# A change to a kernel

A Trainium2 kernel in Tile. Each change is traced through the code before it is run; then its result is given, and at the end why.

## The inputs

From the reference program:

~~~python
D_MODEL = 1024
BATCH = 1
SEQ = 512
DEPTH = 2
GRID_W = 64
CTX_LEN = 256
N_EVEN = (DEPTH + 1) // 2
N_ODD = DEPTH // 2
D_FF = 2816
N_MOD = 9
EPS = 1e-6
NEG_INF = -1e30
GM_CHUNK = 128
GM_GROUPS = 4
GM_WIDTH = D_MODEL // 2
GM_GROUP_CH = GM_WIDTH // GM_GROUPS
HEAD_DIM = 64
N_Q_HEADS = (D_MODEL // 2) // HEAD_DIM
N_KV_HEADS = 2
Q_PER_KV = N_Q_HEADS // N_KV_HEADS
WINDOW = 128
ATT_BLOCK = 128
ROPE_BASE = 10000.0
Q_WIDTH = N_Q_HEADS * HEAD_DIM
KV_WIDTH = N_KV_HEADS * HEAD_DIM
KV_START = 2 * GM_WIDTH + Q_WIDTH
EVEN_IN = KV_START + 2 * KV_WIDTH
EVEN_MIX = GM_WIDTH + Q_WIDTH
RNN_WIDTH = D_MODEL
RG_HEADS = 4
RG_BLOCK = RNN_WIDTH // RG_HEADS
CONV_W = 4
CONV_LEFT = 1
RG_C = 8.0
ODD_IN = 2 * RNN_WIDTH
kernel_name = "hybrid_gmlp_swa_rglru_prefix_dit"
_drawn_inputs = setup_inputs
def setup_inputs(seed: int = 0) -> dict:
    key = jax.random.key(seed)
    ks = jax.random.split(key, 32)
    f32 = jnp.float32
    n = lambda k, s, sc: jax.random.normal(k, s, f32) * sc
    a_init = jax.random.uniform(ks[25], (N_ODD, 2, RNN_WIDTH), f32, 0.9, 0.999)
    return {
        "x": n(ks[0], (BATCH, SEQ, D_MODEL), 1.0),
        "c": n(ks[1], (BATCH, D_MODEL), 1.0),
        "ctx": n(ks[2], (BATCH, CTX_LEN, D_MODEL), 1.0),
        "c_ctx": n(ks[3], (D_MODEL,), 1.0),
        "ada_w": n(ks[4], (DEPTH, D_MODEL, N_MOD * D_MODEL), 0.5 * D_MODEL ** -0.5),
        "ada_b": n(ks[5], (DEPTH, N_MOD * D_MODEL), 0.02),
        "norm_g": 1.0 + n(ks[6], (DEPTH, 3, D_MODEL), 0.02),
        "ffn_w_gate": n(ks[7], (DEPTH, 2, D_MODEL, D_FF), D_MODEL ** -0.5),
        "ffn_w_up": n(ks[8], (DEPTH, 2, D_MODEL, D_FF), D_MODEL ** -0.5),
        "ffn_w_down": n(ks[9], (DEPTH, 2, D_FF, D_MODEL), D_FF ** -0.5),
        "ev_w_in": n(ks[10], (N_EVEN, D_MODEL, EVEN_IN), D_MODEL ** -0.5),
        "ev_w_out": n(ks[11], (N_EVEN, EVEN_MIX, D_MODEL), EVEN_MIX ** -0.5),
        "gm_norm_g": 1.0 + n(ks[12], (N_EVEN, GM_WIDTH), 0.02),
        "gm_ws": n(ks[13], (N_EVEN, GM_GROUPS, GM_CHUNK, GM_CHUNK), GM_CHUNK ** -0.5),
        "gm_bs": 1.0 + n(ks[14], (N_EVEN, GM_GROUPS, GM_CHUNK), 0.02),
        "attn_sink": n(ks[15], (N_EVEN, N_Q_HEADS), 1.0),
        "od_w_in": n(ks[16], (N_ODD, D_MODEL, ODD_IN), D_MODEL ** -0.5),
        "od_w_out": n(ks[17], (N_ODD, RNN_WIDTH, D_MODEL), RNN_WIDTH ** -0.5),
        "conv_w": n(ks[18], (N_ODD, CONV_W, RNN_WIDTH), CONV_W ** -0.5),
        "conv_b": n(ks[19], (N_ODD, RNN_WIDTH), 0.02),
        "rg_wa": n(ks[20], (N_ODD, 2, RG_HEADS, RG_BLOCK, RG_BLOCK), RG_BLOCK ** -0.5),
        "rg_ba": n(ks[21], (N_ODD, 2, RNN_WIDTH), 0.02),
        "rg_wx": n(ks[22], (N_ODD, 2, RG_HEADS, RG_BLOCK, RG_BLOCK), RG_BLOCK ** -0.5),
        "rg_bx": n(ks[23], (N_ODD, 2, RNN_WIDTH), 0.02),
        "rg_lambda": jnp.log(a_init) - jnp.log1p(-a_init),
        "final_norm_g": 1.0 + n(ks[24], (D_MODEL,), 0.02),
    }
def setup_inputs(seed=0):
    import zlib
    import numpy as np
    out = dict(_drawn_inputs(seed))
    spreads = {}
    factors = {'norm_g': 4.906,
     'gm_norm_g': 25.884,
     'gm_bs': 28.88,
     'attn_sink': 8.0,
     'conv_b': 9.182,
     'rg_ba': 46.929,
     'rg_bx': 33.872,
     'final_norm_g': 8.032}
    for name, (base, spread) in spreads.items():
        noise = np.random.default_rng([zlib.crc32(name.encode()), seed]).standard_normal(out[name].shape)
        drawn = base * np.exp(spread * noise) if base else spread * noise
        out[name] = __import__('jax').numpy.asarray(drawn.astype(out[name].dtype))
    for name, factor in factors.items():
        out[name] = (out[name] * factor).astype(out[name].dtype)
    return out
~~~

## The kernel

This version passes the check below. Parts that the changes do not touch are left out, as marked.

~~~python
import heapq
import itertools
import math
from contextlib import ExitStack
import numpy as np
import concourse.bass as bass
import concourse.tile as tile
from concourse import mybir
from concourse._compat import with_exitstack
F32 = mybir.dt.float32
F32R = mybir.dt.float32r
BF16 = mybir.dt.bfloat16
# ... lines 13 to 15 left out
PSUM = bass.MemoryType.PSUM
# ... lines 17 to 20 left out
NCTX = 256
NX = 512
NT = NCTX + NX
# ... lines 24 to 26 left out
TA, TB = (0, 384), (384, 768)
# ... lines 28 to 59 left out
class Clock:
# ... lines 61 to 63 left out
        self.seq = itertools.count()
    def at(self, dt, fn):
        heapq.heappush(self.heap, (self.t + dt, next(self.seq), fn))
    def tick(self):
        while self.heap and self.heap[0][0] <= self.t:
            heapq.heappop(self.heap)[2]()
@with_exitstack
def hybrid_kernel(ctx: ExitStack, tc: tile.TileContext, a: dict, out: bass.AP):
    nc = tc.nc
    pe, act, dve, pool, sp = nc.tensor, nc.scalar, nc.vector, nc.gpsimd, nc.sync
    clk = Clock()
    const = ctx.enter_context(tc.tile_pool(name="const", bufs=1))
    xp = ctx.enter_context(tc.tile_pool(name="xp", bufs=2))
    hp = ctx.enter_context(tc.tile_pool(name="hp", bufs=1))
# ... lines 78 to 86 stand in the diff
    def mm(o, w, x, start, stop, passes=1, again=False):
        pe.matmul(o, w, x, start=start, stop=stop, skip_group_check=again)
        n = 1
        for s in x.shape[1:]:
            n *= s
        clk.t += max(n, 230) / 2.4 + 13.5 if passes == 1 else passes * max(n, 128) / 2.4 + 2.5
    def mm3(o, w, x, start, stop, again=False):
        mm(o, w[0], x[0], start, False, again=again)
        mm(o, w[0], x[1], False, False, again=again)
        mm(o, w[1], x[0], False, stop, again=again)
        clk.tick()
    def split(hi, lo, src, src_hi=None):
        act.activation(hi, src if src_hi is None else src_hi, AF.Copy)
        dve.tensor_tensor(lo, src, hi.bitcast(F32), op=ALU.subtract)
# ... lines 101 to 103 left out
    def rsqrt(v, y, n, scale, where, e=pool):
        s = const.tile([128, 12], F32, tag="rs_" + where, name="rs_" + where)
        m, q = s[:, 0:n], s[:, 4:4 + n]
        dve.tensor_scalar(m, v, scale, EPS, op0=ALU.mult, op1=ALU.add)
        dve.tensor_scalar(q.bitcast(U32), m.bitcast(U32), 1, None, op0=ALU.logical_shift_right)
        dve.tensor_scalar(y.bitcast(U32), q.bitcast(U32), -1.0, float(0x5F3759DF), op0=ALU.mult, op1=ALU.add)
        for _ in range(3):
# ... lines 111 to 118 left out
    def gelu2(dst, x, n):
        t = temp("gelu")[:, 0:n]
        act.activation(t, x, AF.Square)
        dve.scalar_tensor_tensor(t, t, 1.0 / 0.044715, x, op0=ALU.add, op1=ALU.mult)
        act.activation(t, t, AF.Tanh, scale=0.044715 * math.sqrt(2.0 / math.pi))
        dve.scalar_tensor_tensor(dst, t, 1.0, x, op0=ALU.add, op1=ALU.mult)
    order = []
    def slot(name="w"):
        return wp.tile([128, 1024], F32R, tag="w", name=name)
    class Chunk:
# ... lines 129 to 134 left out
        def load(self):
            self.raw = rp.tile([128, 2048], F32, tag="raw", name="raw")
            view = self.raw[:, :self.nk * self.nc].rearrange("p (k c) -> p k c", k=self.nk)
            for dst, src in self.parts:
                sp.dma_start(out=dst(view), in_=src)
        def prep(self):
            n = self.nk * self.nc // 512
            tiles = []
            for i in range(n + 1):
                if i < n:
                    stream["used"] += 1
                    tiles.append(slot())
                    act.activation(tiles[i][:, 0:512], self.raw[:, i * 512:i * 512 + 512], AF.Copy)
                if i > 0:
                    t = tiles[i - 1]
                    dve.tensor_tensor(t[:, 512:1024], self.raw[:, i * 512 - 512:i * 512], t[:, 0:512].bitcast(F32), op=ALU.subtract)
                    self.made[i - 1] = t
                self.wants = i + 1 < n
                if i < n:
                    yield
        def w(self, k, c0, c1):
            p, o = divmod(k * self.nc, 512)
            return self.made[p][:, o + c0:o + c1], self.made[p][:, 512 + o + c0:512 + o + c1]
    class Seven(Chunk):
        step = SEVEN_STEP
        def prep(self):
            v = self.raw.rearrange("p (k c) -> p k c", k=8)
            a11, a21, a12, a22 = v[:, 0:4, 0:128], v[:, 0:4, 128:256], v[:, 4:8, 0:128], v[:, 4:8, 128:256]
            s3 = temp("s3").rearrange("p (k c) -> p k c", k=4)
            src = {7: s3, 1: a11, 6: a11, 5: a21, 2: a12, 4: a22, 3: a12}
            def halves_of(key):
                return [self.made_[key][:, o:o + 512].rearrange("p (k c) -> p k c", k=4) for o in (0, 512)]
            def low(key):
                h, l = halves_of(key)
                dve.tensor_tensor(l, src[key], h.bitcast(F32), op=ALU.subtract)
# ... lines 170 to 176 stand in the diff
                    dve.tensor_tensor(s3, a11, a21, op=ALU.add)
                elif key == 6:
                    dve.tensor_tensor(a21, a21, a22, op=ALU.add)
                    low(before)
                    before = None
                    dve.tensor_tensor(a11, a21, a11, op=ALU.add)
                elif key == 3:
                    dve.tensor_tensor(a12, a11, a12, op=ALU.add)
                act.activation(halves_of(key)[0], src[key], AF.Copy)
                if before is not None:
                    low(before)
                before = key
                self.wants = key != 3
                yield
# ... lines 191 to 196 left out
    def step():
# ... lines 198 to 204 left out
        if next(stream["job"], "over") == "over":
# ... lines 206 to 209 left out
    def beat():
        stream["beating"] = step()
        if stream["beating"]:
            clk.at(order[min(stream["prepped"], len(order) - 1)].step, beat)
    def pump():
        load_ahead()
        if not stream["beating"]:
            stream["beating"] = True
            clk.at(0.0, beat)
# ... lines 219 to 222 left out
    def need(c, key=None):
        load_ahead()
        while (order.index(c) >= stream["prepped"]) if key is None else (key not in c.made):
            assert step(), f"a chunk is used before it is there {stream} {order.index(c)}"
    def cols(src, c0, n):
        return [(lambda v: v, src[:, c0:c0 + n].rearrange("(k p) c -> p k c", p=128))]
    ffn_plan = {}
    for l in range(2):
        for j in range(2):
# ... lines 232 to 246 left out
            if l == 0:
# ... lines 248 to 250 left out
                for i in range(2):
                    cq.append(Chunk(8, 256, [
                        ((lambda v, q=q: v[:, :, q * 64:(q + 1) * 64]),
                         w[:, 1024 + h * 64:1024 + h * 64 + 64].rearrange("(k p) c -> p k c", p=128))
                        for q, h in enumerate((2 * i, 4 + 2 * i, 2 * i + 1, 5 + 2 * i))
# ... lines 256 to 288 left out
    sp.dma_start(out=ident, in_=a["k_ident"])
    rows = []
    def row_load(name, *parts):
        t = temp(name)
        r = 0
        for src, l, n in parts:
            ap = a[src] if l is None else a[src][l:l + 1]
# ... lines 296 to 300 left out
    def columns(*which):
        for i in which:
            t, n, v = rows[i]
            ps = bank()
# ... lines 305 to 307 left out
    ada_stack = ctx.enter_context(ExitStack())
    adap = ada_stack.enter_context(tc.tile_pool(name="adap", bufs=2))
    start = ExitStack()
    sap = start.enter_context(tc.tile_pool(name="start", bufs=4))
    first_w = []
    first_left = [(cc, m) for cc in range(4) for m in (1, 0)]
    def first_load():
        if first_left:
            cc, m = first_left.pop(0)
            w = sap.tile([128, 8, 256], F32, tag="w", name="fw")
            for k in range(0, 8, 4):
                sp.dma_start(out=w[:, k:k + 4], in_=a["ada_w"][0, k * 128:k * 128 + 512, m * 1024 + cc * 256:m * 1024 + cc * 256 + 256]
# ... lines 320 to 324 left out
    stage = []
    def stage_load(i):
        stage.append(wp.tile([128, 1024], F32, tag="w", name="stage"))
        src = a["ctx"][0] if i < 2 else a["x"][0, NCTX * (i // 2 - 1):]
        sp.dma_start(out=stage[i], in_=src[i % 2 * 128:i % 2 * 128 + 128])
    for i in range(3):
        stage_load(i)
    first_load()
    first_load()
    for i in range(3, 6):
        stage_load(i)
    first_load()
    first_load()
# ... lines 338 to 351 stand in the diff
    ada_load(0)
    ada_load(1)
    quarters = adap.tile([128, 128], F32, name="quarters", bufs=1)
    dve.tensor_reduce(quarters[:, 0:32], ident.rearrange("p (q c) -> p c q", q=4), axis=mybir.AxisListType.X, op=ALU.add)
    dve.tensor_copy(quarters[:, 32:128].rearrange("p (q c) -> p q c", q=3), quarters[:, 0:32].unsqueeze(1).to_broadcast([128, 3, 32]))
    columns(0)
    cs = adap.tile([128, 8, 32], F32, name="cs", bufs=1)
    dve.memset(cs, 0.0)
    for v in range(2):
        act.activation(cs[:, :, v], rows[0][2][:, 8 * v:8 * v + 8], AF.Silu)
    row_load("a", ("ada_b", 0, 72), ("norm_g", None, 48))
    row_load("c", ("rg_ba", None, 16), ("rg_bx", None, 16), ("rg_lambda", None, 16))
    row_load("b", ("ada_b", 1, 72), ("conv_w", None, 32), ("conv_b", None, 8))
# ... lines 365 to 371 left out
    mods_done = {}
    def with_bias(l, m, kt, src, v0=0, v1=2):
        dve.tensor_tensor(
            mods[l][:, m, kt:kt + 2, v0:v1], src,
            adab[l][:, m * 8 + kt:m * 8 + kt + 2].unsqueeze(2).to_broadcast([128, 2, v1 - v0]), op=ALU.add)
        mods_done[l, m] = mods_done.get((l, m), 0) + 1
    def ada_jobs():
        late = []
        def finish(l, m, nv, red):
            ps = bank()
            mm(ps[:, 0:32 * nv], quarters, red.rearrange("p c v j -> p (c v j)"), True, True, 4)
            src = ps[:, 0:32 * nv].rearrange("p (c v t q) -> p c t v q", c=4, v=nv, t=2)
            for q in range(4):
                r = slice(32 * q, 32 * q + 32)
                dve.tensor_tensor(
                    mods[l][r, m].rearrange("p (c t) v -> p c t v", t=2)[:, :, :, 0:nv], src[r, :, :, :, q],
                    adab[l][r, m * 8:m * 8 + 8].rearrange("p (c t) -> p c t", t=2).unsqueeze(3).to_broadcast([32, 4, 2, nv]), op=ALU.add)
            mods_done[l, m] = 4
        for i, ((l, m, cc), h) in enumerate(ada_halves):
            ada_load(i + 1)
# ... lines 392 to 423 stand in the diff
    def ada_event():
# ... lines 425 to 431 stand in the diff
        return mods[l][:, m]
    H = ([hp.tile([128, NT], F32R, name=f"hhi{k}") for k in range(DK)],
         [hp.tile([128, NT], F32R, name=f"hlo{k}") for k in range(DK)])
    kept = {}
    def saved(l, j):
        if (l, j) not in kept:
            kept[l, j] = dp.tile([128, 8, NT], F32, name=f"kept{l}{j}")
        return kept[l, j]
    class Norm:
        def __init__(self, l, j, c0, c1):
            self.l, self.j, self.c0, self.c1 = l, j, c0, c1
            self.n = c1 - c0
            self.which = f"{c0 // 384}"
# ... lines 445 to 448 left out
        def add(self, k):
            x = X[k // 4][:, k % 4, self.c0:self.c1]
            if self.j != 1 and (self.l, self.j // 2) in SEVEN:
                clk.at(1500.0, lambda: sp.dma_start(out=saved(self.l, self.j // 2)[:, k, self.c0:self.c1], in_=x))
            if k == 0:
                self.ssq = (const.tile([128, 384], F32, tag="ssq", name="ssq") if self.c1 < NT else temp("ssq"))[:, :self.n]
                act.activation(self.ssq, x, AF.Square)
            else:
                t = temp("sq")[:, :self.n]
# ... lines 458 to 464 left out
        def stats(self):
            nt = self.n // 128
            ps = bank()
            for i in range(nt):
                mm(ps[:, i:i + 1], self.ssq[:, i * 128:(i + 1) * 128], ones[:, 0:1], True, True, 4)
# ... lines 470 to 478 left out
        def spread(self):
            self.rb = bank()
            for i in range(self.n // 128):
                mm(self.rb[:, i * 128:(i + 1) * 128], self.r[:, i:i + 1].to_broadcast([128, 128]), ident, True, True, 4)
        def apply(self, k):
            h = self.h[k] = temp("h")[:, :self.n]
            for s, e, v in segs(self.c0, self.c1):
                o = slice(s - self.c0, e - self.c0)
                dve.scalar_tensor_tensor(h[:, o], X[k // 4][:, k % 4, s:e], self.A[:, k, v:v + 1], self.rb[:, o], op0=ALU.mult, op1=ALU.mult)
                act.activation(H[0][k][:, s:e], h[:, o], AF.Identity, bias=self.B[:, k, v:v + 1])
        def halve(self, k):
            h = self.h.pop(k)
            for s, e, v in segs(self.c0, self.c1):
                o = slice(s - self.c0, e - self.c0)
                dve.scalar_tensor_tensor(H[1][k][:, s:e], h[:, o], self.B[:, k, v:v + 1], H[0][k][:, s:e].bitcast(F32),
                                         op0=ALU.add, op1=ALU.subtract)
            self.left -= 1
            if not self.left and self.c1 == NT:
                bg["on"] = not bg["hold"]
        def run(self, after=2500.0):
            self.left = DK
            self.flush()
            clk.at(after, self._stats)
        def _stats(self):
            self.stats()
            self.prep_mod()
            clk.at(3600.0, self._spread)
        def _spread(self):
            self.spread()
            for k in range(DK):
                clk.at(200.0 + 1100.0 * k, lambda k=k: self.apply(k))
                clk.at(1250.0 + 1100.0 * k, lambda k=k: self.halve(k))
    def ready(c1, norms):
        for nrm in norms:
            while nrm.c0 < c1 and nrm.left:
                clk.t = max(clk.t, clk.heap[0][0])
                clk.tick()
# ... lines 516 to 519 left out
    def update(d, c0, c1, ps, g):
        for s, e, v in segs(c0, c1):
            x = X[d // 4][:, d % 4, s:e]
            dve.scalar_tensor_tensor(x, ps[:, s - c0:e - c0], g[:, d, v:v + 1], x, op0=ALU.mult, op1=ALU.add)
    def ffn(l, j, halves, before, nxt, reserve=(), pre={}):
        hi, lo = H
# ... lines 526 to 529 left out
        after = []
        with tc.tile_pool(name=f"ffn{l}{j}", bufs=4) as fp:
            def gate_up(p, spans, G):
# ... lines 533 to 535 left out
                for c0, c1 in spans:
# ... lines 537 to 540 left out
                    for f in (p, p + 1):
                        o = (f - p) * 128
                        made = (c0, f, 0) in pre
                        pg, pu = (pre[c0, f, i] if made else bank("pgu") for i in range(2))
                        for ps, w in ((pg, wg), (pu, wu)):
                            for k in range(0 if made else DK):
                                mm3(ps[:, 0:n], w.w(k, o, o + 128), (hi[k][:, c0:c1], lo[k][:, c0:c1]), k == 0, k == DK - 1)
                            if ps is pg:
                                s = temp("silu")[:, 0:n]
                                act.activation(s, pg[:, 0:n], AF.Silu)
                        g = temp("g")[:, 0:n]
                        dve.tensor_tensor(g, pu[:, 0:n], s, op=ALU.mult)
                        split(G[f][0][:, c0:c1], G[f][1][:, c0:c1], g)
            def down(f0, ng, G, w, c, d, c0, c1):
                if state["gate"] is None:
                    state["gate"] = gates(l, 2 + 6 * j, 0.5)
                ps = bank("pd")
                for f in range(ng):
                    mm3(ps[:, 0:c1 - c0], w.w(f, d * 128, d * 128 + 128),
                        (G[f0 + f][0][:, c0:c1], G[f0 + f][1][:, c0:c1]), f == 0, f == ng - 1)
                if saving and f0 < 18:
                    v = 1 if c1 <= NCTX else 0
                    t = temp("add")[:, 0:c1 - c0]
                    act.activation(t, ps[:, 0:c1 - c0], AF.Copy, scale=state["gate"][:, 4 * c + d, v:v + 1])
                    pool.dma_start(out=saved(l, j)[:, 4 * c + d, c0:c1], in_=t, accum_op=ALU.add)
                else:
                    update(4 * c + d, c0, c1, ps, state["gate"])
            L, R = slice(0, 384), slice(384, 768)
            saving = (l, j) in SEVEN
            F, forms = {}, []
            def whole(t, k, c):
                dve.tensor_tensor(t, hi[k][:, c].bitcast(F32), lo[k][:, c].bitcast(F32), op=ALU.add)
            def form(k):
# ... lines 574 to 577 left out
                p, q, r = (temp("form")[:, 0:384] for _ in range(3))
                whole(p, k, L)
                whole(q, k, R)
                whole(r, k + 4, R)
                dve.tensor_tensor(p, p, q, op=ALU.subtract)
                dve.tensor_tensor(q, q, r, op=ALU.subtract)
# ... lines 584 to 587 left out
            def last_form(k):
                p, q = (temp("form")[:, 0:384] for _ in range(2))
                whole(p, k + 4, L)
                dve.tensor_tensor(q, F[2][0][:, k].bitcast(F32), F[2][1][:, k].bitcast(F32), op=ALU.add)
                dve.tensor_tensor(p, p, q, op=ALU.subtract)
                split(hi[k][:, R], lo[k][:, R], p)
            def plan_forms(fn, apart):
# ... lines 595 to 598 left out
                        forms.remove(job)
                        job()
                for i, job in enumerate(jobs):
                    clk.at(apart * i, lambda job=job: run(job))
            def flush_forms():
                while forms:
                    forms.pop(0)()
            def operand(key, k):
                if key in (1, 2, 3):
                    kk, c = {1: (k, L), 2: (k + 4, L), 3: (k + 4, R)}[key]
                elif key == 4:
                    kk, c = k, R
                else:
# ... lines 612 to 621 stand in the diff
                    if key == 5 and "last" not in F:
                        F["last"] = True
# ... lines 624 to 652 stand in the diff
                    dve.tensor_tensor(t, src, t, op=ALU.mult)
                    split(G[p + f][0][:, c], G[p + f][1][:, c], t)
                seven(gu[p][0], gate)
                seven(gu[p][1], up)
            spans = [(0, NCTX), (NCTX, NT)] if saving else wide
            if saving:
                F3 = fp.tile([128, 8, 384], F32R, name="form3", bufs=1)
            for gi, (f0, ng, dn) in enumerate(steps):
                G = {f: (fp.tile([128, NT], F32R, tag="ghi", name="ghi"), fp.tile([128, NT], F32R, tag="glo", name="glo"))
                     for f in range(f0, f0 + ng)}
# ... lines 663 to 668 stand in the diff
                        done(*gu[p])
                    for c in range(2):
                        need(dn[c])
                        for d in range(4):
                            for c0, c1 in spans:
                                down(f0, ng, G, dn[c], c, d, c0, c1)
                        done(dn[c])
                    continue
# ... lines 677 to 682 stand in the diff
                        for d in range(8):
                            sp.dma_start(out=X[d // 4][:, d % 4, c0:c1], in_=saved(l, j)[:, d, c0:c1])
                else:
                    for p in (f0, f0 + 2):
                        gate_up(p, wide, G)
                        done(*gu[p])
                bg["on"] = False
                stream.update(reserve)
                for c0, c1 in halves:
                    end = c1 == c_hi
                    nrm = nxt(c0, c1)
                    after.append(nrm)
                    for c in range(2):
# ... lines 696 to 703 left out
    def project_out(chunks, halves, gate, nxt):
        after = [nxt(*h) for h in halves]
        for ti, i in ((0, 0), (0, 1), (1, 0), (0, 2), (0, 3), (1, 1), (1, 2), (1, 3)):
# ... lines 707 to 709 left out
            for d in range(2):
                ps = bank("po")
                for k in range(DK):
                    mm3(ps[:, 0:c1 - c0], ch.w(k, d * 128, d * 128 + 128),
                        (H[0][k][:, c0:c1], H[1][k][:, c0:c1]), k == 0, k == DK - 1)
                update(2 * i + d, c0, c1, ps, gate)
# ... lines 716 to 721 left out
    def even_mixer(before):
        hi, lo = H
        xd = dp.tile([128, 8, NT], F32, name="xd")
        with ExitStack() as es:
            ep = es.enter_context(tc.tile_pool(name="even", bufs=1))
            trp = es.enter_context(tc.tile_pool(name="even_tr", bufs=1))
            def tr(tag, bufs):
                return trp.tile([128, 512], F32R, tag=tag, name=tag, bufs=bufs)
            sinkb = ep.tile([128, 8], F32, name="sinkb")
            sp.dma_start(out=sinkb, in_=a["attn_sink"][0].partition_broadcast(128))
            sink8 = ep.tile([128, 8], F32, name="sink8")
            dve.tensor_scalar(sink8, sinkb, 1.0 / SCALE, None, op0=ALU.mult)
            pm = temp("pm")
            sp.dma_start(out=pm[:, 0:128], in_=a["k_perm"])
            sp.dma_start(out=pm[:, 128:384], in_=a["k_masks"].rearrange("p m n -> p (m n)"))
            perm = ep.tile([128, 128], F32R, name="perm")
            act.copy(perm, pm[:, 0:128])
            masks = ep.tile([128, 2, 128], BF16, name="masks")
            act.copy(masks.rearrange("p m n -> p (m n)"), pm[:, 128:384])
            identb = ep.tile([128, 128], BF16, name="identb")
            act.copy(identb, ident)
            gm = ep.tile([128, 4], F32, name="gm")
            sp.dma_start(out=gm, in_=a["gm_norm_g"][0].rearrange("(g p) -> p g", p=128))
            bsB = ep.tile([128, 512], F32, name="bsB")
            sp.dma_start(out=bsB, in_=a["gm_bs"][0].rearrange("g p -> (g p)").partition_broadcast(128))
# ... lines 747 to 749 left out
            wsr = temp("wsr")
            sp.dma_start(out=wsr.rearrange("p (g q) -> p g q", g=4), in_=a["gm_ws"][0].rearrange("g p q -> p g q"))
            for i in range(2):
                sp.dma_start(out=xd[:, 4 * i:4 * i + 4, :], in_=X[i])
            q_tiles = [ep.tile([128, 2, NT], F32, name=f"q{i}") for i in range(2)]
            KV = rp.tile([128, 2, NT], F32, tag="raw", name="kvraw")
            def Q(i):
                return q_tiles[i // 2][:, i % 2]
            def project_in(i, c0, c1):
                ch = (ckv, cq[0], cq[1])[i // 2]
                need(ch)
                ps = bank()
                for k in range(DK):
                    w = ch.w(k, (i % 2) * 128, (i % 2) * 128 + 128)
                    mm3(ps[:, 0:c1 - c0], w, (hi[k][:, c0:c1], lo[k][:, c0:c1]), k == 0, k == DK - 1)
                act.copy(KV[:, i, c0:c1] if i < 2 else Q(i - 2)[:, c0:c1], ps[:, 0:c1 - c0])
            def rope(src):
                s_hi, s_lo = tr("sh", 2), tr("sl", 2)
                split(s_hi, s_lo, src)
                ps = bank()
                mm(ps, perm, s_hi, True, False)
                mm(ps, perm, s_lo, False, True)
                t2 = temp()
                dve.tensor_tensor(t2, ps, rope_s, op=ALU.mult)
                dve.tensor_tensor(src, src, rope_c, op=ALU.mult)
                dve.tensor_tensor(src, src, t2, op=ALU.add)
# ... lines 776 to 778 left out
            def values(t0, t1):
                c = slice(t0 * 128, t1 * 128)
                ps = bank()
# ... lines 782 to 784 left out
            def fill_u(i, c0, c1):
# ... lines 786 to 791 left out
                ps = bank()
                for k in range(DK):
                    mm3(ps[:, 0:384], ch.w(k, o, o + 128), (hi[k][:, c0:c1], lo[k][:, c0:c1]), k == 0, k == DK - 1)
# ... lines 795 to 798 left out
            def fill_z(t):
# ... lines 800 to 802 left out
                ps = bank()
                for i in range(2):
                    for k in range(DK):
                        o = ps[:, i * 256:i * 256 + 256]
                        whi, wlo = cz[i].w(k, 0, 256)
                        mm(o, hi[k][:, c], whi, k == 0, False)
                        mm(o, hi[k][:, c], wlo, False, False)
                        mm(o, lo[k][:, c], whi, False, k == DK - 1)
                        clk.tick()
                z, zn = temp("z"), temp("zn")
                gelu2(z, ps, 512)
                st = ep.tile([128, 2], F32, tag="zst", name="zst", bufs=2)
# ... lines 815 to 822 left out
            def fill_s(t):
                zh, zl = Z.pop(t)
                U = gated["u"]
                c = slice(t * 128, t * 128 + 128)
                ps = bank()
                for g in range(4):
                    s = slice(g * 128, (g + 1) * 128)
                    mm3(ps[:, s], (zh[:, s], zl[:, s]), (ws_hi[:, s], ws_lo[:, s]), True, True)
                t1 = temp("gz")
# ... lines 832 to 843 left out
            class Unit:
# ... lines 845 to 848 left out
                def weigh(self):
# ... lines 850 to 855 left out
                    st = self.st = ep.tile([128, 2, 12], F32, tag="ast", name="ast", bufs=4)
                    def scores(o, i, c0, c1, stop):
                        s = slice(i * 128, i * 128 + 128)
                        mm(o, qh[r, s], kv[r, 0, c0:c1], True, False)
                        mm(o, ql[r, s], kv[r, 0, c0:c1], False, False)
                        mm(o, qh[r, s], kv[r, 1, c0:c1], False, stop)
                    self.kblocks = [0, 1]
                    S = {}
                    if kind == "x":
# ... lines 865 to 867 left out
                        for hh in range(2):
                            ps = bank("sl")
                            scores(ps[:, 0:n], 2 * p + hh, NCTX + k0 * 128, NCTX + k1 * 128, False)
                            edge = [(0, 0)] * (j > 0) + [(n - 128, 1)] * (j < 3)
                            for e, (o, m) in enumerate(edge):
                                mm(ps[:, o:o + 128], identb, masks[:, m], False, e == len(edge) - 1)
                            S[hh] = ps
                            dve.tensor_reduce(st[:, hh, 1:2], ps[:, 0:n], axis=mybir.AxisListType.X, op=ALU.max)
                    pc = bank("sc")
                    for hh in range(2):
                        scores(pc[:, hh * 256:hh * 256 + 256], 2 * p + hh, 0, NCTX, True)
                    dve.tensor_reduce(st[:, :, 0:1], pc.rearrange("p (h n) -> p h n", h=2), axis=mybir.AxisListType.X, op=ALU.max)
# ... lines 880 to 886 left out
                    Pc = temp("pc")
                    for hh in range(2):
                        b = st[:, hh, 2:3]
                        act.activation(Pc[:, hh * 256:hh * 256 + 256], pc[:, hh * 256:hh * 256 + 256], AF.Exp,
                                       bias=b, scale=SCALE, accum_out=st[:, hh, 4:5])
                        if kind == "x":
                            P[hh] = temp("pl")
                            act.activation(P[hh][:, 0:n], S[hh][:, 0:n], AF.Exp, bias=b, scale=SCALE, accum_out=st[:, hh, 5:6])
                    for hh in range(2):
                        act.activation(st[:, hh, 6:7], sinkb[:, h0 + hh:h0 + hh + 1], AF.Exp, bias=st[:, hh, 2:3])
                    self.src = [[Pc[:, hh * 256 + b * 128:hh * 256 + b * 128 + 128] for b in range(2)]
                                + ([P[hh][:, b * 128:b * 128 + 128] for b in range(k1 - k0)] if kind == "x" else [])
                                for hh in range(2)]
                def turn(self, store):
                    self.store = store
                    nb = len(self.kblocks)
                    for b in range(0, nb, 2):
                        ps = bank("pt")
                        m = min(2, nb - b)
                        for bb in range(m):
                            for hh in range(2):
                                o = (bb * 2 + hh) * 128
                                pe.transpose(ps[:, o:o + 128], self.src[hh][b + bb], ident)
                                clk.t += 107
                        split(store[b // 2][0][:, 0:m * 256], store[b // 2][1][:, 0:m * 256], ps[:, 0:m * 256])
                    del self.src
                    st = self.st
                    dve.tensor_reduce(st[:, :, 7:8], st[:, :, 4:7], axis=mybir.AxisListType.X, op=ALU.add)
                    dve.reciprocal(st[:, :, 8:9], st[:, :, 7:8])
                def gather(self):
                    r, st = self.r, self.st
                    ps = bank("pv")
                    nb = len(self.kblocks)
                    for b, kb in enumerate(self.kblocks):
                        s, v = slice((b % 2) * 256, (b % 2) * 256 + 256), slice(kb * 128, kb * 128 + 128)
                        ph, pl = self.store[b // 2]
                        mm3(ps[:, 0:256], (kv[:, 2, v], kv[:, 3, v]), (ph[:, s], pl[:, s]), b == 0, b == nb - 1)
                    for hh in range(2):
                        mm(ps[:, 256 + hh * 128:384 + hh * 128], st[:, hh, 8:9].to_broadcast([128, 128]), ident, True, True, 4)
                    w = temp("w")
                    act.copy(w[r, 0:256], ps[r, 256:512])
# ... lines 928 to 936 left out
            rope_c, rope_s = temp("rope_c"), temp("rope_s")
            sp.dma_start(out=rope_c, in_=a["k_cos"])
            sp.dma_start(out=rope_s, in_=a["k_sin"])
# ... lines 940 to 942 left out
            def store_of(kind):
                if kind == "c":
                    return next(narrow)
                if not stores:
# ... lines 947 to 949 left out
                    wide = [slot("pw") for _ in range(3)]
                    raw = rp.tile([128, 2048], F32R, tag="raw", name="praw")
# ... lines 952 to 957 left out
            def fill_in(i):
# ... lines 959 to 968 left out
                elif i == 2:
                    values(3, 6)
                elif i > 2:
                    rope(Q(i - 3)[:, NCTX:])
            def gating_weights():
                ps = bank()
# ... lines 975 to 979 left out
            late = ([lambda i=i, t=t: fill_u(i, *t) for i in range(4) for t in (TA, TB)]
                    + [lambda t=t: fill_z(t) for t in range(6)])
            for n, f in enumerate(late):
                i = FILL0 + n * FILLN // len(late)
# ... lines 984 to 990 left out
            for i, u in enumerate(units):
# ... lines 992 to 996 left out
                for f in fills.pop(i, ()):
# ... lines 998 to 1007 left out
            for c0, c1 in (TA, TB):
                for k in range(DK):
                    split(hi[k][:, c0:c1], lo[k][:, c0:c1], (U[:, k] if k < 4 else Q(k - 4))[:, c0:c1])
            stream.update(limit=SLOTS, ahead=2)
            pump()
            for i in range(2):
                X[i] = xp.tile([128, 4, NT], F32, tag="x", name=f"x{i}")
                sp.dma_start(out=X[i], in_=xd[:, 4 * i:4 * i + 4, :])
    def odd_mixer(before):
        hi, lo = H
        xd = dp.tile([128, 8, NX], F32, name="xd1")
        for i in range(2):
            sp.dma_start(out=xd[:, 4 * i:4 * i + 4, :], in_=X[i][:, :, NCTX:])
        with tc.tile_pool(name="odd", bufs=1) as op:
            sc = op.tile([128, 2, 16], F32, name="sc")
            spp, spn = sc[:, 0], sc[:, 1]
            scr = temp("scr")
# ... lines 1025 to 1027 left out
            act.activation(z, ab, AF.Exp, scale=-1.0)
# ... lines 1029 to 1049 left out
            def xx_mm(k, c0, c1):
# ... lines 1051 to 1054 left out
                ps = xps[k, c0] = bank()
                for kk in range(DK):
                    mm3(ps[:, 0:384], ch.w(kk, o, o + 128), (hi[kk][:, c0:c1], lo[kk][:, c0:c1]), kk == 0, kk == DK - 1)
                if k % 2 and c0:
                    done(ch)
            def conv(k):
                xr = op.tile([128, 774], F32, tag="xr", name="xr", bufs=2)
                for c in (slice(0, 1), slice(257, 260), slice(772, 774)):
                    pool.memset(xr[:, c], 0.0)
                ps = xps.pop((k, 0))
                act.copy(xr[:, 1:257], ps[:, 0:256])
                act.copy(xr[:, 260:388], ps[:, 256:384])
                act.copy(xr[:, 388:772], xps.pop((k, 384))[:, 0:384])
                y = XC[k] = area["xc"][:, k % 4]
                for o, n, d in ((0, 256, 0), (259, 512, 256)):
                    act.activation(y[:, d:d + n], xr[:, o:o + n], AF.Identity, bias=convb[:, k:k + 1], scale=convw[:, k:k + 1])
# ... lines 1071 to 1085 left out
            def do_rg(k):
# ... lines 1087 to 1094 left out
                for q, dst, b in ((0, r, rgba), (1, i, rgbx)):
                    for d in range(2):
                        for c0, c1 in (TA, TB):
                            ps = bank()
                            for kk in range(2):
                                mm3(ps[:, 0:384], ch.w(4 * d + 2 * q + kk, jt * 128, jt * 128 + 128),
# ... lines 1101 to 1105 left out
                for d in range(2):
                    act.activation(m[d], r[d], AF.Tanh, scale=spp[:, d * 8 + k:d * 8 + k + 1])
                for d in range(2):
                    act.activation(hs[d], r[d], AF.Exp, scale=spn[:, d * 8 + k:d * 8 + k + 1])
# ... lines 1110 to 1119 left out
                cc, cx = slice(NCTX - 1, None, -1), slice(NT - 1, NCTX - 1, -1)
                dve.tensor_tensor_scan(m[1][:, cc], hs[1][:, cc], b[1][:, cc], 0.0, op0=ALU.mult, op1=ALU.add)
# ... lines 1122 to 1125 left out
            def do_gx(k):
# ... lines 1127 to 1129 left out
                ps = bank()
                for kk in range(DK):
                    mm3(ps, ch.w(kk, o, o + 128), (hi[kk][:, NCTX:], lo[kk][:, NCTX:]), kk == 0, kk == DK - 1)
                if k % 2:
                    done(ch)
                v = temp("gx") if k in made else S[k]
# ... lines 1136 to 1154 left out
            for c0, c1 in (XA, XB):
                for k in range(DK):
                    split(hi[k][:, c0:c1], lo[k][:, c0:c1], S[k][:, c0 - NCTX:c1 - NCTX])
            for i in range(2):
                X[i] = xp.tile([128, 4, NT], F32, tag="x", name=f"x{i}")
                sp.dma_start(out=X[i][:, :, NCTX:], in_=xd[:, 4 * i:4 * i + 4, :])
# ... lines 1161 to 1165 left out
    pre = {(0, f, i): None for f in range(2) for i in range(2)}
    def first_ada(cc, between=lambda: None):
        pss = {}
        for m in (1, 0):
            w = first_w.pop(0)
            ps = pss[m] = bank()
            for k in range(DK):
                mm(ps[0:32, 0:256], cs[:, k, :], w[:, k, :], k == 0, k == DK - 1, 4)
            first_load()
        between()
        ks = slice(2 * cc, 2 * cc + 2)
        for m in (1, 0):
            mt = temp("mt").rearrange("p (t r) -> p t r", r=32)
# ... lines 1179 to 1181 left out
            with_bias(0, m, 2 * cc, mt[:, 0:2, 0:2])
        dve.scalar_tensor_tensor(A0[:, ks], mods[0][:, 1, ks], 1.0, normg[:, ks].unsqueeze(2).to_broadcast([128, 2, 2]),
                                 op0=ALU.add, op1=ALU.mult)
    X = [xp.tile([128, 4, NT], F32, tag="x", name=f"x{i}") for i in range(2)]
# ... lines 1186 to 1188 left out
    def arrive(c0, c1):
        for i in range(c0 // 128, c1 // 128):
            src = stage[i]
            for h in range(2):
                ps = bank()
                for k in range(4):
                    pe.transpose(ps[:, k * 128:(k + 1) * 128], src[:, (4 * h + k) * 128:(4 * h + k + 1) * 128], ident)
                dve.tensor_copy(X[h][:, :, i * 128:(i + 1) * 128], ps.rearrange("p (k t) -> p k t", k=4))
            act.activation(src, src, AF.Square, accum_out=ssq0[:, i:i + 1])
# ... lines 1198 to 1206 left out
        for k in ks:
            nrm.halve(k)
    def save_first(c0, c1):
        for i in range(2):
            sp.dma_start(out=saved(0, 0)[:, 4 * i:4 * i + 4, c0:c1], in_=X[i][:, :, c0:c1])
    one = arrive(*TA)
    first_ada(0, lambda: columns(1))
    one.spread()
    need(order[1])
    for cc in range(4):
        ks = (2 * cc, 2 * cc + 1)
        first_norm(one, *ks)
        if cc < 3:
# ... lines 1220 to 1227 stand in the diff
                    (H[0][k][:, 0:384], H[1][k][:, 0:384]), k == 0, k == DK - 1)
        if cc == 1:
            save_first(*TA)
            columns(2, 3)
            two.spread()
            first_norm(two, 0, 1, 2)
        if cc == 2:
            save_first(*TB)
            first_norm(two, 3, 4, 5)
        for _ in range(6):
            ada_step()
    first_norm(two, 6, 7)
    start.close()
    stream["limit"] = SLOTS
# ... lines 1242 to 1251 stand in the diff
        ada_step()
    ada_stack.close()
    odd_mixer(norms)
    halves = (XA, XB)
    norms = project_out(cwo1, halves, gates(1, 5, 0.5), norm_of(1, 2))
    fin = {}
    class Final:
        def __init__(self, c0, c1):
            self.c0, self.n = c0, (c1 - c0) // 128
            if not fin:
                fin["g"] = wp.tile([128, 1024], F32, tag="w", name="fg")
                sp.dma_start(out=fin["g"][:, 0:1024], in_=a["final_norm_g"].partition_broadcast(128))
            self.st = const.tile([128, self.n, 4], F32, tag="fst", name="fst", bufs=2)
            self.o = {}
        def add(self, k):
            if k == 3:
                clk.at(600.0, lambda: self.turn(0))
        def turn(self, h):
            for i in range(self.n):
                t = self.c0 + i * 128
                ps = bank("pf")
                for k in range(4):
                    pe.transpose(ps[:, k * 128:(k + 1) * 128], X[h][:, k, t:t + 128], ident)
                o = self.o[h, i] = temp("o")
                act.activation(o, ps, AF.Square, accum_out=self.st[:, i, h:h + 1])
                dve.tensor_tensor(o, ps, fin["g"][:, h * 512:(h + 1) * 512], op=ALU.mult)
        def run(self):
            clk.at(600.0, self.emit)
        def emit(self):
            self.turn(1)
            st, n = self.st, self.n
            dve.tensor_tensor(st[:, :, 2], st[:, :, 0], st[:, :, 1], op=ALU.add)
            r = const.tile([128, n], F32, tag="fr", name="fr", bufs=2)
            rsqrt(st[:, :, 2], r, n, 1.0 / D, "f", dve)
            for i in range(n):
                for h in range(2):
                    o = self.o[h, i]
                    if h:
                        dve.tensor_scalar(o, o, r[:, i:i + 1], None, op0=ALU.mult)
                    else:
                        act.activation(o, o, AF.Copy, scale=r[:, i:i + 1])
                    t = self.c0 + i * 128 - NCTX
                    sp.dma_start(out=out[0, t:t + 128, h * 512:(h + 1) * 512], in_=o)
    ffn(1, 1, halves, norms, Final)
    while clk.heap:
        clk.t = clk.heap[0][0]
        clk.tick()
_INS = ["x", "c", "ctx", "c_ctx", "ada_w", "ada_b", "norm_g", "ffn_w_gate", "ffn_w_up", "ffn_w_down", "ev_w_in",
# ... lines 1300 to 1316 left out
~~~

## The check

Each version is built for the chip and then run in the instruction-level simulator with its race detector on. The run must end, and the outputs must be finite and agree with the reference within bounds. A version can fail by a data race, a semaphore race, a deadlock, NaN or inf, wrong values, a read of memory that it has not written, or a refusal by the build. The simulator fills memory that was never written with NaN and refuses most reads of bytes that still belong to an earlier tile. Tile gives a tile its slot at its first write; tiles of one tag take their slots in the order in which the code first writes them, while other ready work may be reordered; a deadlock over slots is found when the kernel is built.

## Change 1, to the kernel above

~~~diff
--- before.py
+++ after.py
@@ -78,9 +78,16 @@
     wp = ctx.enter_context(tc.tile_pool(name="wp", bufs=SLOTS))
     rp = ctx.enter_context(tc.tile_pool(name="rp", bufs=2))
     tp = ctx.enter_context(tc.tile_pool(name="tp", bufs=8))
-    psp = ctx.enter_context(tc.tile_pool(name="psp", bufs=8, space=PSUM))
+    psp = ctx.enter_context(tc.tile_pool(name="psp", bufs=6, space=PSUM))
+    psx = ctx.enter_context(tc.tile_pool(name="psx", bufs=2, space=PSUM))
     dp = ctx.enter_context(tc.tile_pool(name="dp", bufs=1, space=DRAM))
+    banks = {"n": 0, "six": False}
     def bank(name="ps"):
+        banks["n"] = (banks["n"] + 1) % 8
+        if banks["n"] >= 6 and banks["six"]:
+            banks["n"] = 0
+        if banks["n"] >= 6:
+            return psx.tile([128, 512], F32, tag="px", name=name)
         return psp.tile([128, 512], F32, tag="ps", name=name)
     def temp(name="t"):
         return tp.tile([128, 512], F32, tag="t", name=name)
@@ -170,7 +177,7 @@
                 self.made[key] = (h, l)
             self.made_ = {}
             before = None
-            for key in (7, 1, 6, 5, 2, 4, 3):
+            for key in (1, 7, 6, 2, 5, 4, 3):
                 stream["used"] += 1
                 self.made_[key] = slot()
                 if key == 7:
@@ -338,14 +345,14 @@
     stream.update(limit=0, ahead=2, used=6)
     pump()
     stream["ahead"] = 0
-    ada_halves = [(j, h) for j in [(0, m, cc) for m in (2, 4, 3, 5, 7, 6, 8) for cc in range(4)]
-                  + [(1, m, cc) for m in (1, 0, 2, 4, 3, 5, 7, 6, 8) for cc in range(4)] for h in range(2)]
+    ada_halves = [(j, h) for j in [(0, m, cc) for m in (2, 4, 3, 5, 7, 6, 8) for cc in range(2)]
+                  + [(1, m, cc) for m in (1, 0, 2, 4, 3, 5, 7, 6, 8) for cc in range(2)] for h in range(4)]
     ada_tiles, ada_seen = {}, set()
     def ada_load(i):
         if i < len(ada_halves) and i not in ada_seen:
             (l, m, cc), h = ada_halves[i]
-            w = adap.tile([128, 4, 256], F32, tag="aw", name="aw")
-            sp.dma_start(out=w, in_=a["ada_w"][l, h * 512:h * 512 + 512, m * 1024 + cc * 256:m * 1024 + cc * 256 + 256]
+            w = adap.tile([128, 2, 512], F32, tag="aw", name="aw")
+            sp.dma_start(out=w, in_=a["ada_w"][l, h * 256:h * 256 + 256, m * 1024 + cc * 512:m * 1024 + cc * 512 + 512]
                          .rearrange("(k p) c -> p k c", p=128))
             ada_tiles[i] = w
             ada_seen.add(i)
@@ -392,32 +399,32 @@
             w = ada_tiles.pop(i)
             nv = 1 if l == 1 and m >= 5 else 2
             if h == 0:
-                acc = adap.tile([128, 2, 256], F32, tag="acc", name="acc")
-            for k in range(4):
+                acc = adap.tile([128, 2, 512], F32, tag="acc", name="acc", bufs=1)
+            for k in range(2):
                 for v in range(nv):
-                    s = cs[:, h * 4 + k, v:v + 1]
+                    s = cs[:, h * 2 + k, v:v + 1]
                     if h == 0 and k == 0:
                         dve.tensor_scalar(acc[:, v, :], w[:, k, :], s, None, op0=ALU.mult)
                     else:
                         dve.scalar_tensor_tensor(acc[:, v, :], w[:, k, :], s, acc[:, v, :], op0=ALU.mult, op1=ALU.add)
                     yield
-                if k == 3 and late:
-                    late.pop(0)()
-            if h == 1:
+            if late:
+                late.pop(0)()
+            if h == 3:
                 if cc == 0:
                     red = adap.tile([128, 4, nv, 8], F32, tag=f"red{nv}", name="red", bufs=1)
-                t = adap.tile([128, 512], F32, tag="acc", name="acc_t")[:, 0:nv * 256]
-                dve.transpose(t, acc[:, 0:nv].rearrange("p v c -> p (v c)"))
-                yield
-                dve.tensor_reduce(red[:, cc], t.rearrange("p (v j r) -> p v j r", v=nv, r=32), axis=mybir.AxisListType.X, op=ALU.add)
-                yield
-                if cc == 3:
+                for v in range(nv):
+                    t = temp("acc_t")
+                    dve.transpose(t, acc[:, v])
+                    dve.tensor_reduce(red[:, 2 * cc:2 * cc + 2, v], t.rearrange("p (c j r) -> p c j r", c=2, r=32), axis=mybir.AxisListType.X, op=ALU.add)
+                    yield
+                if cc == 1:
                     late.append(lambda l=l, m=m, nv=nv, red=red: finish(l, m, nv, red))
         for _ in range(3):
             yield
         late.pop(0)()
     ada = ada_jobs()
-    bg = {"on": True, "hold": False, "over": False}
+    bg = {"on": True, "hold": False, "over": False, "every": 2000.0}
     def ada_step():
         if next(ada, "over") == "over":
             bg["over"] = True
@@ -425,7 +432,7 @@
         if bg["on"]:
             ada_step()
         if not bg["over"]:
-            clk.at(500.0 if mods_done.get((0, 2), 0) < 4 else 800.0, ada_event)
+            clk.at(800.0 if mods_done.get((0, 2), 0) < 4 else bg["every"], ada_event)
     def mod(l, m):
         while mods_done.get((l, m), 0) < 4:
             ada_step()
@@ -612,10 +619,17 @@
                     h, lw = {5: F[1], 6: F[2], 7: (F3[:, 0:4], F3[:, 4:8])}[key]
                     return h[:, k], lw[:, k]
                 return hi[kk][:, c], lo[kk][:, c]
+            held = {}
+            def hold():
+                banks["six"] = True
+                for n in (6, 5):
+                    held[n] = psx.tile([128, 512], F32, tag="px", name="seeded")[:, 0:384]
+                    mm(held[n], hi[0][:, 0:128], hi[0][:, L], True, True)
             def seven(ch, emit):
-                ps = {n: bank("pgu")[:, 0:384] for n in (7, 1, 6, 5)}
-                u, v, w = (temp("uvw")[:, 0:384] for _ in range(3))
-                for key, to in ((7, 7), (1, 1), (6, 6), (5, 5), (2, 1), (4, 7), (3, 5)):
+                ps = {n: bank("pgu")[:, 0:384] for n in (1, 7)}
+                ps.update(held)
+                u, v = (temp("uv")[:, 0:384] for _ in range(2))
+                for key, to in ((1, 1), (7, 7), (6, 6), (2, 1), (5, 5), (4, 6), (3, 5)):
                     need(ch, key)
                     if key not in (1, 2, 3):
                         flush_forms()
@@ -624,29 +638,30 @@
                         plan_forms(last_form, 2000.0)
                     h, lw = ch.made[key]
                     for k in range(4):
-                        mm3(ps[to], (h[:, k], lw[:, k]), operand(key, k), k == 0 and key == to, k == 3, again=key != to)
+                        w, x = (h[:, k], lw[:, k]), operand(key, k)
+                        mm3(ps[to], w, x, k == 0 and key in (1, 7), k == 3, again=key not in (1, 7))
                     stream["used"] -= 1
                     pump()
                     if key == 1:
-                        act.copy(u, ps[1])
+                        act.activation(ps[6], ps[1], AF.Copy, scale=-1.0)
                     elif key == 6:
-                        dve.tensor_tensor(u, ps[6], u, op=ALU.subtract)
-                        dve.tensor_tensor(v, ps[7], u, op=ALU.add)
-                    elif key == 5:
-                        dve.tensor_tensor(v, v, ps[5], op=ALU.subtract)
-                        emit(1, R, v)
+                        act.activation(ps[5], ps[6], AF.Copy, scale=-1.0)
+                    elif key == 7:
+                        act.copy(u, ps[7])
                     elif key == 2:
                         emit(0, L, ps[1])
+                    elif key == 5:
+                        dve.tensor_tensor(v, u, ps[5], op=ALU.subtract)
+                        emit(1, R, v)
                     elif key == 4:
-                        dve.tensor_tensor(w, ps[7], u, op=ALU.add)
-                        emit(1, L, w)
+                        dve.tensor_tensor(u, u, ps[6], op=ALU.add)
+                        emit(1, L, u)
                     elif key == 3:
-                        dve.tensor_tensor(u, ps[5], u, op=ALU.subtract)
-                        emit(0, R, u)
+                        emit(0, R, ps[5])
             def gate_up_seven(p, G):
                 s = {}
                 def gate(f, c, src):
-                    t = s[f, c.start] = temp("silu")[:, 0:384] if (f, c) == (0, L) else src
+                    t = s[f, c.start] = src if f else temp("silu")[:, 0:384]
                     act.activation(t, src, AF.Silu)
                 def up(f, c, src):
                     t = s[f, c.start]
@@ -663,6 +678,8 @@
                 if gi < len(steps) - 1:
                     for p in range(f0, f0 + ng, 2):
                         if saving and p:
+                            if not held:
+                                hold()
                             gate_up_seven(p, G)
                             continue
                         gate_up(p, halves if p == 0 else wide, G)
@@ -677,6 +694,7 @@
                 if saving:
                     gate_up_seven(f0, G)
                     gate_up_seven(f0 + 2, G)
+                    banks.update(six=False, n=5)
                     for i in range(2):
                         X[i] = xp.tile([128, 4, NT], F32, tag="x", name=f"x{i}")
                     for c0, c1 in halves:
@@ -1220,8 +1238,9 @@
             first_ada(cc + 1)
         if cc == 0:
             two = arrive(*TB)
-            for key in pre:
-                pre[key] = bank("pre")
+            for i, key in enumerate(pre):
+                pre[key] = bank("pre") if i < 2 else psx.tile([128, 512], F32, tag="px", name="pre")
+            banks["six"] = True
         for k in ks:
             for (c, f, i), ps in pre.items():
                 mm3(ps[:, 0:384], (wg, wu)[i].w(k, f * 128, f * 128 + 128),
@@ -1242,10 +1261,10 @@
     clk.at(0.0, ada_event)
     halves = (TA, TB)
     norms = ffn(0, 0, halves, [], norm_of(0, 1), {"ahead": 1}, pre)
-    bg.update(on=True, hold=True)
+    bg.update(on=True, hold=True, every=6000.0)
     even_mixer(norms)
     norms = project_out(cwo0, halves, gates(0, 5, 1.0), norm_of(0, 2))
-    bg["hold"] = False
+    bg.update(hold=False, every=2500.0)
     norms = ffn(0, 1, halves, norms, norm_of(1, 0))
     norms = ffn(1, 0, halves, norms, norm_of(1, 1))
     while not bg["over"]:
~~~

### Trace

1. The diff, hunk by hunk.
 - PSUM pools: `psp` drops to 6 banks, `psx` gets 2 (tag `px`), and `bank()` rotates over them with `banks`.
 - `Seven.prep`: key order becomes 1, 7, 6, 2, 5, 4, 3.
 - `ada_halves`, `ada_load`: 2 column blocks of 512, 4 row blocks of 256, tile [128,2,512].
 - `ada_jobs`: `acc` is [128,2,512] with one buffer, and the transpose goes into `temp("acc_t")`.
 - `bg["every"]`: event intervals.
 - `hold`/`seven`: banks 6 and 5 are held in `px`, seeded by ScalarE, and accumulated with start=False.
 - `gate`: Silu in place for f=1.
 - Call sites: `hold()`, `banks.update(six=False, n=5)`, `pre` split over the pools.

2. PSUM space. 6 + 2 tiles of [128,512] F32 are 2 KiB each, so 8 banks, which is all of PSUM. The sum fits exactly.

3. Does `pre` get the intended pools? The printed calls to `bank()` from n=0 run as follows: `columns(0)` gives 1; `arrive(*TA)` makes 6, so n=7; `first_ada(0)` gives 0 and 1; `columns(1)` gives 2; `one.spread()` gives 3 (`psp`); `first_ada(1)` gives 4 and 5; `arrive(*TB)` gives 6, 7, 0, 1, 2, 3; the two `bank("pre")` give 4 and 5, both `psp`. The other two take `px`, whose earlier tiles are transposes emptied by `dve.tensor_copy`. Lines 1198 to 1206 and 365 to 371 are left out; a hidden `bank()` there could shift this count. On the printed lines it aligns.

4. Slots while `six` is True at the start. `psp` holds 2 `pre`, then rb of `one` and `two`: 4 of 6. `first_ada` needs two at once (`pss[m]` for m=1, 0), which fit. `columns` tiles are transient. Both are emptied without work that needs a later bank.

5. Split pools elsewhere. With `six` False a `px` tile is every seventh and eighth call. Could two long-lived `px` tiles wait for a later `px` tile? The long-lived ones are `self.rb`, `xps`, and the attention scores. Their releases are DVE and ACT reads (`apply`, `conv`, Exp); the Exp of the local scores also needs the later `pc` bank, which the rotation puts in `psp` or in the other `px` slot, so no cycle appears.

6. `Seven.prep`, by hand. Key 1: hi of a11. Key 7: s3 = a11+a21, hi, then `low(1)` reads a11, still raw. Key 6: a21 += a22, `low(7)` reads s3, `before = None`, then a11 = a21 + a11, hi of a11. Key 2: hi of a12, `low(6)` reads the new a11. Key 5: hi of a21, `low(2)` reads a12 unchanged. Key 4: hi of a22, `low(5)`. Key 3: a12 = a11+a12, hi, `low(4)`. Every low half reads the value its high half was made from. Key 3's own low half comes after the loop as before, in lines not printed. `seven` consumes in the same order, so the `w` slots free in the order they are taken.

7. Algebra of `seven`. M is each product.
 - Old: (0,L)=M1+M2; (1,R)=M7+M6−M1−M5; (1,L)=M7+M4+M6−M1; (0,R)=M5+M3−M6+M1.
 - New: ps[6] starts at −M1, then +M6. ps[5] starts at −(M6−M1), then +M5. (1,R)= u−ps[5] = M7−M5+M6−M1. Key 4 goes to ps[6]: u+ps[6] = M7+M6−M1+M4. Key 3 goes to ps[5]: M1−M6+M5+M3. (0,L)= ps[1] after key 2. All four agree.
 - ps[5] is seeded after key 6 and before key 4 alters ps[6]; tracked accesses to the tile keep that order.

8. Does a start=False matmul add to what ScalarE wrote? The Trainium skill's PSUM page says VectorE and ScalarE writes neither set nor clear the written bits, and a matmul without `first_mm` adds only where the bit is set. `hold` runs `mm(held[n], hi[0][:, 0:128], hi[0][:, L], True, True)`: M=128 covers all quadrants, N=384 covers all columns used, so the bits are set for 0:384 of each held bank. In `seven`, only `start=k == 0 and key in (1, 7)` clears bits, and those keys write ps[1] and ps[7] in `psp` banks. A clear covers one 2 KiB bank, and the two held tiles are separate banks. The bits stay set until the last `seven` is done.

9. Can anything else take the held banks? `hold` sets `banks["six"] = True`, so `bank()` wraps to 0 and never returns `px`, event-driven `finish` and `spread` included. `six` goes False only after both last `gate_up_seven` calls, and no `seven` follows in that ffn. The next `px` tiles must wait, each for the last read of the held tile (ps[5] or ps[6]) whose slot it takes. In the first ffn, the `pre` `px` tiles are read by `gate_up(0, ...)` before `hold` at p=2. The values of the dummy matmul are wholly overwritten by the seed over 0:384, so nothing of it survives.

10. Repeat calls. On the second `seven`, the ScalarE seed of ps[6] follows the earlier DVE read at key 4; ps[5]'s follows the emit at key 3. These are same-tile accesses that Tile orders. ScalarE reading and writing PSUM in F32 is legal, and each DVE instruction has one PSUM input.

11. Forms. Key 1 now precedes the flush but reads only `hi[k][:, L]` and `lo[k][:, L]`, which the printed form code leaves alone. Key 7 flushes before reading F3. `last_form` overwrites `hi[k][:, R]`, is planned at key 5 after a flush, and key 4 comes next and flushes first. Key 3 reads k+4, R, untouched.

12. `gate`. f=0 sources are PSUM (ps[1], ps[5]) and go to a temp; f=1 sources are u and v in SBUF, done in place. Four temps survive to `up`, plus two new, plus s3: 7, against the old 8 (four, three, s3). One `acc_t` at a time adds at most a short-lived eighth, released by the following reduce.

13. Ada. Rows h*256..+256 with `cs[:, h * 2 + k]` cover 8 slices. Block of 512 viewed as c=2, j=8, r=32 lands in `red[:, 2*cc:2*cc+2, v]`, shape [128,2,8], the old layout. `acc` is 4 KiB once, formerly 2 KiB twice; `aw` stays 4 KiB. `finish` is popped at the next h=0, before the next `red` write at h=3. The last one is popped by the closing `late.pop(0)()`.

14. Weighing. No fault is found on the printed lines. The riskiest new access is the accumulation onto a ScalarE seed in ps[6] and ps[5]; the `hold` matmul with start=True and the `six` flag close it. Remaining doubt lies in the hidden `bank()` count and slot pressure on the smaller pools. The forecast is that the version passes.

Verdict before the run: it passes the check (chance of passing: 82 in 100).

### Result

The version passed the check. It also gave the right result on a Trainium2 chip.

## Why change 1 passed

A near version deadlocked:

~~~text
DeadlockException: Deadlock detected!
Tile ps_581 (needed by I-582, InstMatmult from kernel.py::95) is waiting for a slot of tag 'px' of pool 'psx' (bufs=2); all of that tag's slots are held by pre_406, pre_407.
Tile w_948 (needed by I-949, InstActivation from kernel.py::192) is waiting for a slot of tag 'w' (without tag= or offset=, a tile's tag is its name) of pool 'wp' (bufs=12); all of that tag's slots are held by w_273, w_275, w_278, w_281, w_285, w_287, w_290, w_293, w_412, w_426, w_496, w_513.
[cut]
~~~

From that version to this one:

~~~diff
--- before.py
+++ after.py
@@ -1239,6 +1239,7 @@
         if cc == 0:
             two = arrive(*TB)
-            for key in pre:
-                pre[key] = bank("pre")
+            for i, key in enumerate(pre):
+                pre[key] = bank("pre") if i < 2 else psx.tile([128, 512], F32, tag="px", name="pre")
+            banks["six"] = True
         for k in ks:
             for (c, f, i), ps in pre.items():
~~~

The easiest place to break was the four `pre` tiles. They gather gate and up sums over all four `cc` trips and are read only in `gate_up`, so they hold their slots for long. `px` has two.

The near version took all four with `bank("pre")` and left `six` False. The rotation at that point gives 4, 5, 6 and 7, so two land in `px`; the message names `pre_406` and `pre_407`. A later rotating `bank()` then also reaches `px`: `ps_581`, needed by a matmult. That matmul stands ahead of the last `pre` matmuls, and the reads that free `px` come after those. Likely it is a `pss[m]` bank of `first_ada`; the message gives only the name. The `w_948` wait is likely a consequence, since its slots hold weights.

Here two `pre` tiles are put in `px` on purpose, and `banks["six"] = True` makes `bank()` wrap to 0 at 6, so no later `bank()` call asks for `px` until `banks.update(six=False, n=5)`; only `hold()` takes `px` tiles in between, after `gate_up` at p=0, which reads the `pre` tiles. The same flag guards the seeded banks of `hold()`. The rule, that a tile waits for a slot of its tag, comes from the message; the wrap comes from the code. The deadlock is found at build, so nothing of the near version reaches a chip.

The trace in hindsight. The forecast was right. Steps 3, 4 and 9 decided the slot question: the count to 4 and 5, the `six` flag, and the `pre` tiles being read before `hold`. Step 8 closed the other real risk, the accumulation onto a ScalarE seed.



Step 5 listed long-lived `px` tiles without `pre`, and no step said that an unflagged rotation would deadlock on it. Step 3 rested on left-out lines; the two held `px` slots in the near version and the pass here agree with a first `pre` at 4. The pass also closes the doubts about slot pressure in step 14, and the chip run confirms the seeded sums.

To carry over. When a rotating bank allocator is split over two pools, count which pool each long-lived accumulator lands in. Where such accumulators hold all of a pool's slots, check that no later rotating request reaches it before their last matmuls and readers are issued.
